# A change to a kernel

A Trainium2 kernel in Tile for eight cores. Each change is traced through the code before it is run; then its result is given, and at the end why.

## The inputs

From the reference program:

~~~python
D_MODEL = 1024
BATCH = 1
SEQ = 512
DEPTH = 1
ATTN_HEADS = 8
ATTN_HEAD_DIM = 64
ATTN_WIDTH = ATTN_HEADS * ATTN_HEAD_DIM
HGRN_HEADS = 8
HGRN_HEAD_DIM = 64
HGRN_WIDTH = HGRN_HEADS * HGRN_HEAD_DIM
MIX_WIDTH = ATTN_WIDTH + HGRN_WIDTH
IN_SIZES = (ATTN_WIDTH, ATTN_WIDTH, ATTN_WIDTH, HGRN_WIDTH, HGRN_WIDTH, HGRN_WIDTH, HGRN_WIDTH)
IN_WIDTH = sum(IN_SIZES)
MOBA_BLOCK = 256
MOBA_TOPK = 3
Q_BLOCK = 64
HGRN_CHUNK = 64
N_BUCKETS = 32
MAX_DISTANCE = 128
N_GROUPS = 4
EXPERTS_PER_GROUP = 4
N_EXPERTS = N_GROUPS * EXPERTS_PER_GROUP
EXPERT_TOPK = 2
D_EXPERT = 512
LN_EPS = 1e-5
RMS_EPS = 1e-6
DEEPNORM_ALPHA = (2.0 * DEPTH) ** 0.25
DEEPNORM_BETA = (8.0 * DEPTH) ** -0.25
kernel_name = 'hybrid_moba_hgrn2_hiermoe_deepnorm'
_drawn_inputs = setup_float32
def setup_float32(seed: int = 0) -> dict:
    key = jax.random.key(0)
    ks = jax.random.split(key, 20)
    f32 = jnp.float32
    nrm = lambda k, shape: jax.random.normal(k, shape, f32)
    beta = DEEPNORM_BETA
    col_scale = jnp.concatenate([jnp.full((s,), sc, f32) for s, sc in
                                 zip(IN_SIZES, (1.0, 1.0, beta, 1.0, 1.0, beta, 1.0))])
    return {
        'x': nrm(ks[0], (BATCH, SEQ, D_MODEL)),
        'w_in': nrm(ks[1], (DEPTH, D_MODEL, IN_WIDTH)) * D_MODEL ** -0.5 * col_scale,
        't5_bias': nrm(ks[2], (N_BUCKETS, ATTN_HEADS)) * 0.5,
        'hgrn_lb_logits': nrm(ks[3], (DEPTH + 1, HGRN_WIDTH)) * 0.5,
        'hgrn_norm_w': 1.0 + 0.01 * nrm(ks[4], (DEPTH, HGRN_WIDTH)),
        'w_o': nrm(ks[5], (DEPTH, MIX_WIDTH, D_MODEL)) * MIX_WIDTH ** -0.5 * beta,
        'ln1_g': 1.0 + 0.01 * nrm(ks[6], (DEPTH, D_MODEL)),
        'ln1_b': 0.01 * nrm(ks[7], (DEPTH, D_MODEL)),
        'w_group': nrm(ks[8], (DEPTH, D_MODEL, N_GROUPS)) * D_MODEL ** -0.5,
        'b_group': 0.01 * nrm(ks[9], (DEPTH, N_GROUPS)),
        'w_expert': nrm(ks[10], (DEPTH, N_GROUPS, D_MODEL, EXPERTS_PER_GROUP)) * D_MODEL ** -0.5,
        'b_expert': 0.01 * nrm(ks[11], (DEPTH, N_GROUPS, EXPERTS_PER_GROUP)),
        'w_gate': nrm(ks[12], (DEPTH, N_EXPERTS, D_MODEL, D_EXPERT)) * D_MODEL ** -0.5,
        'w_up': nrm(ks[13], (DEPTH, N_EXPERTS, D_MODEL, D_EXPERT)) * D_MODEL ** -0.5,
        'w_down': nrm(ks[14], (DEPTH, N_EXPERTS, D_EXPERT, D_MODEL)) * D_EXPERT ** -0.5 * beta,
        'ln2_g': 1.0 + 0.01 * nrm(ks[15], (DEPTH, D_MODEL)),
        'ln2_b': 0.01 * nrm(ks[16], (DEPTH, D_MODEL)),
    }
def setup_float32(seed=0):
    import zlib
    import numpy as np
    out = dict(_drawn_inputs(seed))
    spreads = {}
    factors = {'t5_bias': 3.17,
     'hgrn_lb_logits': 2.69,
     'hgrn_norm_w': 8.0,
     'ln1_g': 4.435,
     'ln1_b': 4.144,
     'b_group': 8.0,
     'b_expert': 8.0,
     'ln2_g': 5.722,
     'ln2_b': 5.715}
    for name, (base, spread) in spreads.items():
        noise = np.random.default_rng([zlib.crc32(name.encode()), seed]).standard_normal(out[name].shape)
        drawn = base * np.exp(spread * noise) if base else spread * noise
        out[name] = jnp.asarray(drawn.astype(out[name].dtype))
    for name, factor in factors.items():
        out[name] = (out[name] * factor).astype(out[name].dtype)
    return out
def setup_inputs():
    return {k: jnp.asarray(v).astype(jnp.bfloat16) for k, v in setup_float32(0).items()}
~~~

## The kernel

This version passes the check below. Parts that the changes do not touch are left out, as marked.

~~~python
import math
import numpy as np
import ml_dtypes
from contextlib import ExitStack
from concourse import mybir
import concourse.bass as bass
BF = mybir.dt.bfloat16
F16 = mybir.dt.float16
F32 = mybir.dt.float32
U8 = mybir.dt.uint8
ACT = mybir.ActivationFunctionType
ALU = mybir.AluOpType
AX = mybir.AxisListType
ALPHA = 2.0 ** 0.25
LN_EPS = 1e-5
RMS_EPS = 1e-6
GROUPS = [list(range(8))]
C8 = ("core_a", "core_b", "hbm")
def input_shard_spec():
    return {
        "t5_bias": (None, C8),
        "hgrn_lb_logits": (None, C8),
        "hgrn_norm_w": (None, C8),
        "w_gate": (None, C8, None, None),
        "w_up": (None, C8, None, None),
        "w_down": (None, C8, None, None),
    }
def _buckets(n):
    n = np.maximum(n, 0)
    nf = np.maximum(n, 1).astype(np.float32)
    large = 16 + (np.log(nf / np.float32(16)) / np.float32(math.log(8.0)) * np.float32(16)).astype(np.int32)
    return np.where(n < 16, n, np.minimum(large, 31))
def _consts():
    i = np.arange(128)
    r, c = i[:, None], i[None, :]
    cols = {}
    parts = []
    pos = 0
    def put(name, a):
        nonlocal pos
        cols[name] = (pos, pos + a.shape[1])
        parts.append(np.asarray(a, np.float32))
        pos += a.shape[1]
    def level(h):
        blk = (c // (2 * h)) * 2 * h
        ref = blk + h - 1
        return np.where(c > ref, (r > ref) & (r <= c), (r > c) & (r <= ref)) * 1.0
    put("ident", (r == c) * 1.0)
    mid = (c // 32) * 32 + 15
    diag = ((r > mid) & (r <= c)) * 1.0 - ((r > c) & (r <= mid)) * 1.0
# ... lines 51 to 54 left out
    put("ustrict", (r < c) * 1.0)
    put("iota", np.broadcast_to(c, (128, 128)) * 1.0)
    put("pair", (r % 64 == c % 64) / 1024.0)
    tt = np.zeros((128, 4, 64))
    for t in range(4):
        tt[:, t] = (np.arange(64)[None, :] == (r % 16) * 4 + t)
    put("blk64", (r // 64 == c // 64) / 64.0)
    put("sel", tt.reshape(128, 256))
    m = np.arange(640)
    dist = 511 - m
# ... lines 65 to 70 left out
    bf = ml_dtypes.bfloat16
    return cols, np.concatenate(parts, 1).astype(bf), oh.astype(bf), maskd
def kernel(tc, ins, outs):
    nc = tc.nc
# ... lines 75 to 78 left out
    rdram = nc.dram_tensor("rbias_scratch", [1, 640], BF)
    NOSYNC = mybir.DependencyInfo(mybir.DependencyClass.NoSync, mybir.DependencyReason.DATA)
    SYNC = mybir.DependencyInfo(mybir.DependencyClass.Sync, mybir.DependencyReason.DATA)
    with ExitStack() as st:
        sb = st.enter_context(tc.sbuf_pool(name="sb", bufs=1))
# ... lines 84 to 86 left out
        def T(shape, dt, name, tag=None):
            return sb.tile(shape, dt, name=name, tag=tag or name)
        cnt = [0]
        def PS(shape, dt=F32, pool="A"):
            cnt[0] += 1
            return pools[pool].tile(shape, dt, name="ps%s%d" % (pool, cnt[0]), tag="ps" + pool)
        mm = nc.tensor.matmul
        act = nc.scalar.activation
        V_, G_ = nc.vector, nc.gpsimd
        def tts(out, a, b, op, eng=V_):
            eng.tensor_tensor(out, a, b, op=op)
        def tsc(out, a, s1, op0, s2=None, op1=None, eng=V_):
            if op1 is None:
                eng.tensor_scalar(out, a, s1, None, op0=op0)
            else:
                eng.tensor_scalar(out, a, s1, s2, op0=op0, op1=op1)
        def stt(out, a, s, b, op0, op1, eng=V_, **kw):
            eng.scalar_tensor_tensor(out, a, s, b, op0=op0, op1=op1, **kw)
        nc.scalar.preload_act_table_set("natural_log_exp_and_others")
        cst = T([128, cnp.shape[1]], BF, "cst")
        cs = lambda n: cst[:, cols[n][0]:cols[n][1]]
        nc.scalar.dma_start(out=cst[:, 0:128], in_=ctab[:, 0:128])
        xs = T([128, 4, 1024], BF, "xs", "g0")
        xsrc = ins["x"][0].rearrange("(t p) d -> p t d", p=128)
        nc.scalar.dma_start(out=xs[:, 0, :], in_=xsrc[:, 0, :])
        nc.scalar.dma_start(out=xs[:, 1, :], in_=xsrc[:, 1, :])
# ... lines 113 to 117 left out
        V_.memset(warm[:], 0.0)
        nc.sync.dma_start(out=oh[:], in_=otab[:, :])
        nc.sync.dma_start(out=tb[0:32, :], in_=ins["t5_bias"][:, :])
        pid = nc.sync.partition_id()
        w = T([128, 8, 7, 64], BF, "w", "g2")
        wsrc = ins["w_in"][0].rearrange("(k p) (j h c) -> p k j h c", p=128, j=7, h=8)
        spq = [None]
        def SP(out, in_):
            d = nc.sync.dma_start(out=out, in_=in_)
            if spq[0] is not None:
                tc.add_manual_dep(d.ins, spq[0].ins.name, NOSYNC, reason="order")
            spq[0] = d
            return d
        def load_w(dst, src):
            SP(w[:, :, dst, :], wsrc[:, :, src, bass.ds(pid, 1), :].rearrange("p k h c -> p k (h c)"))
        AQ, AK, HQ, HF, HG, HI, AV = [slice(64 * i, 64 * i + 64) for i in range(7)]
# ... lines 134 to 141 left out
        prow = T([3, 128], BF, "prow")
        G_.dma_start(out=prow[0:2, :], in_=bass.AP(ins["hgrn_lb_logits"][:, :].tensor, 0, [[64, 2], [0, 2], [1, 64]]))
        G_.dma_start(out=prow[2:3, :], in_=bass.AP(ins["hgrn_norm_w"][:, :].tensor, 0, [[64, 1], [0, 2], [1, 64]]))
        lnr = T([16, 128], BF, "lnr")
        wrr = T([40, 128, 4], BF, "wrr")
        maskd = T([128, 2, 128], U8, "maskd")
        G_.dma_start(out=lnr[0:8, :], in_=ins["ln1_g"][0].rearrange("(c p) -> c p", p=128))
        G_.dma_start(out=lnr[8:16, :], in_=ins["ln1_b"][0].rearrange("(c p) -> c p", p=128))
        G_.dma_start(out=wrr[0:8], in_=ins["w_group"][0].rearrange("(c p) g -> c p g", p=128))
        G_.dma_start(out=wrr[8:40], in_=ins["w_expert"][0].rearrange("g (c p) e -> (g c) p e", p=128))
        G_.dma_start(out=maskd[:], in_=mtab[:, :, :])
        front = st.enter_context(ExitStack())
        front.enter_context(tc.manual_schedule(engines={mybir.EngineType.PE}))
        ident = cs("ident")
# ... lines 156 to 158 left out
        for _ in range(7):
# ... lines 160 to 175 left out
        wo = T([128, 8, 1024], BF, "wo")
# ... lines 177 to 186 left out
        lnb = T([128, 4, 512], BF, "lnb")
        for i, n in enumerate(("ln1_g", "ln1_b", "ln2_g", "ln2_b")):
            SP(lnb[:, i, :], bass.AP(ins[n][:, :].tensor, 0, [[512, 2], [0, 64], [1, 512]]))
        wg = T([128, 2, 8, 512], BF, "wg")
        wu = T([128, 2, 8, 512], BF, "wu")
        wd = T([128, 2, 4, 1024], BF, "wd")
        def load_e(tile, name, e):
            return SP(tile[:, e], ins[name][0, e].rearrange("(k p) f -> p k f", p=128))
        load_e(wg, "w_gate", 0)
# ... lines 196 to 217 left out
        psQ = PS([128, 256])
        def proj_feat(out, cs_):
            for k in range(8):
                for h in range(2):
                    mm(out[64 * h:64 * h + 64, :], lhsT=wv[:, k, cs_], rhs=xT[:, k, 256 * h:256 * h + 256], start=(k == 0), stop=(k == 7))
# ... lines 223 to 248 left out
        GW = T([128, 8, 20], F32, "GW")
        tts(GW[:], wrf[:], lnc[:, 0:8].unsqueeze(2).to_broadcast([128, 8, 20]), ALU.mult, eng=G_)
        GH = T([128, 8, 3, 20], F16, "GH")
# ... lines 252 to 266 left out
        psV = PS([128, 4, 128])
        def proj_v(t):
            for k in range(8):
                mm(psV[:, t, :], lhsT=xT[:, k, t * 128:(t + 1) * 128], rhs=wv[:, k, 320:448], start=(k == 0), stop=(k == 7))
# ... lines 271 to 283 left out
        D = [PS([128, 512]) for _ in range(2)]
# ... lines 285 to 295 left out
        def att_scores(i):
            n = 128 * (i + 1)
            ps = PS([128, 512], pool="B")
            mm(ps[:, 0:n], lhsT=aqT[:, 128 * i:128 * i + 128], rhs=akT[:, 0:n], start=True, stop=False)
            mm(ps[:, 0:n], lhsT=cs("flip"), rhs=wr[:, 512 - n:512], start=False, stop=True)
            nm = T([128, 1], F32, "nm%d" % i)
            V_.tensor_reduce(nm[:], ps[:, 0:n], axis=AX.X, op=ALU.max, negate=True)
            P = T([128, 512], BF, "P%d" % i)
            act(P[:, 0:n], ps[:, 0:n], ACT.Exp, bias=nm[:, 0:1], accum_out=rs[:, i:i + 1])
            V_.reciprocal(rs[:, 4 + i:5 + i], rs[:, i:i + 1])
            tsc(P[:, 0:n], P[:, 0:n], rs[:, 4 + i:5 + i], ALU.mult)
            Pt.append(P)
        PT = T([128, 4, 512], BF, "PT")
        def att_transpose(i):
            pt = PS([128, 4, 128], BF, "B")
            for j in range(i + 1):
                nc.tensor.transpose(pt[:, j, :], Pt[i][:, 128 * j:128 * j + 128], ident)
            V_.tensor_copy(PT[:, 0:i + 1, 128 * i:128 * i + 128], pt[:, 0:i + 1, :])
# ... lines 314 to 323 left out
        WGA = T([128, 8, 32], F16, "WGA")
        with tc.collective(replica_groups=GROUPS, shared_outs=[WGA[:]], sems=1) as cc:
            (rsem,) = cc.sems
            inc = cc.remote_dma_broadcast_einops(WGA[:], WGo[:], remote_sem=rsem, repeat="R p f -> S p R f")
            cc.wait_inc(rsem, inc, acquire=[WGA[:]])
        att_scores(1)
        V = T([128, 4, 64], F32, "V")
        Va = T([128, 4, 64], BF, "Va")
        E = T([128, 2, 512], F32, "E")
# ... lines 333 to 353 left out
        AA = T([128, 2, 3, 128], F32, "AA")
# ... lines 355 to 370 left out
        ones = T([128, 128], BF, "ones")
# ... lines 372 to 380 left out
        for u in range(2):
            mm(dq[64:128, u, :], lhsT=gT[:, u, 0, hi_], rhs=pre, start=True, stop=False)
            mm(dq[64:128, u, :], lhsT=gT[:, u, 1, hi_], rhs=pre, start=False, stop=(u == 0))
            if u == 1:
                mm(dq[64:128, u, :], lhsT=gT[:, 0, 0, hi_], rhs=ones[:], start=False, stop=False)
                mm(dq[64:128, u, :], lhsT=gT[:, 0, 1, hi_], rhs=ones[:], start=False, stop=True)
        kt = T([128, 2, 64], F32, "kt")
        tts(kt[:], gT[:, :, 0, lo_], gT[:, :, 1, lo_], ALU.add, eng=G_)
        act(kt[:], kt[:], ACT.Exp)
        tsc(kt[:], kt[:], -1.0, ALU.mult, 1.0, ALU.add, eng=G_)
        ekt = T([128, 2, 64], F32, "ekt")
        act(ekt[:], dk, ACT.Exp)
        eqh = T([128, 2, 128], F32, "eqh")
        act(eqh[64:128], dq[64:128], ACT.Exp)
        kht = T([128, 2, 128], F32, "kht")
        G_.memset(kht[:], 0.0)
        tts(kht[:, :, 64:128], kt[:], ekt[:], ALU.mult, eng=G_)
        qh = T([128, 2, 128], F32, "qh")
        tts(qh[64:128], qs[64:128], eqh[64:128], ALU.mult, eng=G_)
        psG = PS([128, 256])
        proj_feat(psG, HG)
        sg = T([128, 256], F32, "sgate")
        act(sg[:], psG[:], ACT.Exp, scale=-1.0)
        act(sg[:], sg[:], ACT.Ln, bias=1.0)
        act(sg[:], sg[:], ACT.Exp, scale=-1.0)
        att_transpose(0)
        for h in range(2):
            Ah = AA[:, h, 0:3:2, :]
            V_.copy_predicated(Ah, maskd[:], pa[h][:, 0:2, :])
            for b in range(2):
                act(Ah[64 * b:64 * b + 32, :, 64 * b + 32:64 * b + 64], pa[h][64 * b:64 * b + 32, 2:4, 64 * b + 32:64 * b + 64], ACT.Copy)
            act(Ah[0:64, :, 64:128], pb[h][0:64, 0:2, 64:128], ACT.Copy)
            act(AA[:, h, 1, :], pb[h][:, 2, :], ACT.Copy)
        pidp = G_.partition_id()
        xmy = T([128, 8, 64], BF, "xmy")
        G_.tensor_copy(xmy[:], xT[:].rearrange("p k (s q) -> p k s q", s=8)[:, :, bass.ds(pidp, 1), :].rearrange("p k s q -> p k (s q)"))
        onesh = T([128, 64], F16, "onesh")
        G_.memset(onesh[:], 1.0)
        pgw = PS([64, 100], pool="C")
        for k in range(8):
            mm(pgw[:, 0:60], lhsT=onesh[:], rhs=GH[:, k].rearrange("p i e -> p (i e)"), start=(k == 0), stop=(k == 7))
# ... lines 422 to 425 left out
        ngws = T([64, 20], F32, "ngws")
        tts(ngws[:], gx[:, 0:20], gx[:, 20:40], ALU.add, eng=G_)
        tsc(ngws[:], ngws[:], -1.0, ALU.mult, eng=G_)
        bws = T([64, 20], F32, "bws")
        tts(bws[:], gx[:, 40:60], brb[:], ALU.add, eng=G_)
        lgx = T([64, 20], F32, "lgx")
        tts(lgx[:], gx[:, 60:80], gx[:, 80:100], ALU.add, eng=G_)
        tsc(lgx[:], lgx[:], ALPHA, ALU.mult, eng=G_)
        def keep_warm(n, rhs, pool="B"):
            p = PS([128, 512], pool=pool)
            for _ in range(n):
                mm(p[:, 0:rhs.shape[-1]], lhsT=warm[:, 0:128], rhs=rhs, start=True, stop=True)
        pairf = T([128, 128], F32, "pairf")
        G_.tensor_copy(pairf[:], cs("pair"))
        att_scores(2)
        att_transpose(1)
# ... lines 442 to 445 left out
        S0 = T([128, 64], F32, "S0")
        act(S0[64:128, :], pS0[64:128, :], ACT.Copy)
        po = PS([128, 256])
        for h in range(2):
            mm(po[hs[h], :], lhsT=V[:, 2 * h, :], rhs=AA[:, h, 0:2].rearrange("p b t -> p (b t)"), start=True, stop=False)
        for h in range(2):
            mm(po[hs[h], 128:256], lhsT=V[:, 2 * h + 1, :], rhs=AA[:, h, 2], start=False, stop=(h == 0))
        mm(po[64:128, :], lhsT=S0[64:128, :], rhs=qh[64:128].rearrange("p u t -> p (u t)"), start=False, stop=True)
        sq = T([128, 256], BF, "sq")
        act(sq[:], po[:], ACT.Square)
        ow = T([128, 256], F32, "ow")
        stt(ow[:], po[:], nwc, sg[:], ALU.mult, ALU.mult)
        att_transpose(2)
        pss = PS([128, 256])
        mm(pss[:], lhsT=cs("blk64"), rhs=sq[:], start=True, stop=True)
        epsr = T([128, 2], F32, "epsr")
        G_.memset(epsr[:, 0:1], RMS_EPS)
        G_.memset(epsr[:, 1:2], LN_EPS)
        epsc = epsr[:, 1:2]
        ri = T([128, 256], F32, "ri")
        act(ri[:], pss[:], ACT.Ln, bias=epsr[:, 0:1])
        act(ri[:], ri[:], ACT.Exp, scale=-0.5)
        FT = T([128, 512], F16, "FT")
        tts(FT[64:128, 256:512], ow[hi_, :], ri[hi_, :], ALU.mult, eng=G_)
        tts(FT[64:128, 0:256], ow[lo_, :], ri[lo_, :], ALU.mult)
        att_transpose(3)
        paT = PS([64, 512], pool="C")
        for i in range(4):
            for j in range(i + 1):
                mm(paT[:, 128 * i:128 * i + 128], lhsT=Va[:, j, :], rhs=PT[:, j, 128 * i:128 * i + 128], start=(j == 0), stop=(j == i))
        act(FT[0:64, :], paT[:], ACT.Copy)
        keep_warm(9, warm[:])
        RX = T([128, 8, 64], F16, "RX")
        with tc.collective(replica_groups=GROUPS, shared_outs=[RX[:]], sems=1) as cc:
            (rsem,) = cc.sems
            inc = cc.remote_dma_broadcast_einops(RX[:], FT[:].rearrange("p (s f) -> p s f", s=8), remote_sem=rsem, rearrange="R p S f -> S p R f")
            tr1 = cc.last_trigger
            cc.wait_inc(rsem, inc, acquire=[RX[:]])
        d = load_e(wu, "w_up", 0)
        tc.add_manual_dep(d.ins, tr1.ins.name, SYNC, reason="hold")
        pl = PS([64, 20])
# ... lines 487 to 489 left out
        for h in range(8):
            for b in range(2):
                mm(pm[64 * b:64 * b + 64, :], lhsT=RX[:, h, :], rhs=wo[:, h, 512 * b:512 * b + 512], start=(h == 0), stop=(h == 7))
        def residual_stats(z, x, p, name):
            sq_ = T([128, 512], F32, name + "q", "sqz")
            s_ = T([128, 4], F32, name + "s")
            for b in range(2):
                sl = slice(256 * b, 256 * b + 256)
                stt(z[:, sl], x[:, sl], ALPHA, p[:, sl], ALU.mult, ALU.add, accum_out=s_[:, 2 * b:2 * b + 1])
                act(sq_[:, sl], z[:, sl], ACT.Square, accum_out=s_[:, 2 * b + 1:2 * b + 2])
            pst = PS([128, 2])
            for b in range(2):
                mm(pst[:], lhsT=pairf[:], rhs=s_[:, 2 * b:2 * b + 2], start=(b == 0), stop=(b == 1))
            a = T([128, 5], F32, name + "a")
            V_.tensor_copy(a[:, 0:2], pst[:])
            stt(a[:, 2:3], a[:, 0:1], a[:, 0:1], a[:, 1:2], ALU.mult, ALU.subtract)
            act(a[:, 3:4], a[:, 2:3], ACT.Ln, bias=epsc, scale=-1.0)
            act(a[:, 3:4], a[:, 3:4], ACT.Exp, scale=-0.5)
            stt(a[:, 4:5], a[:, 0:1], -1.0, a[:, 3:4], ALU.mult, ALU.mult)
            return a[:, 0:1], a[:, 3:4], a[:, 4:5]
        z = T([128, 512], F32, "z")
        lg = T([64, 20], F32, "lg")
        tts(lg[:], pl[:], lgx[:], ALU.add)
        mean, rstd, nmr = residual_stats(z, xo_, pm, "l1")
        stt(lg[:], ngws[:], mean[0:64], lg[:], ALU.mult, ALU.add)
        stt(lg[:], lg[:], rstd[0:64], bws[:], ALU.mult, ALU.add)
        sm = T([64, 16], F32, "sm")
        V_.tensor_reduce(sm[:, 0:1], lg[:, 0:4], axis=AX.X, op=ALU.max)
        gm = T([64, 4], F32, "gm")
        tsc(gm[:], lg[:, 0:4], sm[:, 0:1], ALU.subtract)
        ge = T([64, 4], F32, "ge")
        act(ge[:], gm[:], ACT.Exp, accum_out=sm[:, 1:2])
        pen = T([64, 4], F32, "pen")
        tsc(pen[:], gm[:], 0.0, ALU.is_lt, -1e30, ALU.mult)
        el = T([64, 16], F32, "el")
        tts(el[:].rearrange("p (g e) -> p g e", g=4), lg[:, 4:20].rearrange("p (g e) -> p g e", g=4), pen[:].unsqueeze(2).to_broadcast([64, 4, 4]), ALU.add)
        m8 = T([64, 8], F32, "m8")
        V_.max(m8[:], el[:])
        ed = T([64, 17], F32, "ed")
        tsc(ed[:, 0:16], el[:], m8[:, 0:1], ALU.subtract)
        tts(ed[:, 16:17], m8[:, 1:2], m8[:, 0:1], ALU.subtract)
        ee = T([64, 17], F32, "ee")
        le = act(ee[:], ed[:], ACT.Exp)
        tsc(sm[:, 3:4], ee[:, 16:17], 1.0, ALU.add, sm[:, 1:2], ALU.mult)
        V_.reciprocal(sm[:, 4:5], sm[:, 3:4])
        comb = T([64, 16], F32, "comb")
        tsc(comb[:], el[:], m8[:, 1:2], ALU.is_ge, sm[:, 4:5], ALU.mult)
        tts(comb[:], comb[:], ee[:, 0:16], ALU.mult)
        x1 = T([128, 512], F32, "x1")
        x1bs = [T([128, 256], BF, "x1b%d" % i) for i in range(2)]
        x1t = T([128, 512], F32, "x1t")
        CA = T([128, 4, 16], F32, "CA")
        XA = T([128, 4, 1024], BF, "XA")
        qa, qb = slice(0, 256), slice(256, 512)
        act(x1t[:, qa], z[:, qa], ACT.Identity, scale=rstd, bias=nmr)
        tts(x1t[:, qa], x1t[:, qa], lnb[:, 0, qa], ALU.mult)
        tts(x1bs[0][:], x1t[:, qa], lnb[:, 1, qa], ALU.add)
        la = act(x1t[:, qb], z[:, qb], ACT.Identity, scale=rstd, bias=nmr)
        tts(x1t[:, qb], x1t[:, qb], lnb[:, 0, qb], ALU.mult, eng=G_)
        tts(x1bs[1][:], x1t[:, qb], lnb[:, 1, qb], ALU.add, eng=G_)
        keep_warm(12, x1bs[0][:])
        with tc.collective(replica_groups=GROUPS, shared_outs=[CA[:], XA[:]], sems=3) as cc:
            r0, r1, r2 = cc.sems
            for r, q in ((r1, 0), (r2, 1)):
                i1 = 0
                for b in range(2):
                    o = 512 * b + 256 * q
                    i1 += cc.remote_dma_broadcast_einops(
                        XA[:, :, o:o + 256], x1bs[q][64 * b:64 * b + 64, :].rearrange_multi_partition("(p t) f -> p t f", t=4), remote_sem=r,
                        repeat="R p t f -> S (R p) t f")
            tr2 = cc.last_trigger
            i0 = cc.remote_dma_broadcast_einops(
                CA[:], comb[:].rearrange_multi_partition("(p t) f -> p t f", t=4), remote_sem=r0,
                repeat="R p t f -> S (R p) t f")
            cc.wait_inc(r0, i0, acquire=[CA[:]])
            cm = T([128, 4, 2], F32, "cm")
            G_.tensor_copy(cm[:], CA[:].rearrange("p t (s e) -> p t s e", e=2)[:, :, bass.ds(pidp, 1), :].rearrange("p t s e -> p t (s e)"))
            cc.wait_inc(r1, i1, acquire=[XA[:, :, 0:256], XA[:, :, 512:768]])
            cc.wait_inc(r2, i1, acquire=[XA[:, :, 256:512], XA[:, :, 768:1024]])
        for tile, n, e in ((wg, "w_gate", 1), (wu, "w_up", 1), (wd, "w_down", 0), (wd, "w_down", 1)):
            d = load_e(tile, n, e)
            tc.add_manual_dep(d.ins, tr2.ins.name, SYNC, reason="hold")
        tl = nc.scalar.preload_act_table_set("silu_and_others")
        for i in (la, le):
            tc.add_manual_dep(tl.ins, i.ins.name, NOSYNC, reason="table")
        tts(x1[:, qa], x1t[:, qa], lnb[:, 1, qa], ALU.add, eng=G_)
        tts(x1[:, qb], x1t[:, qb], lnb[:, 1, qb], ALU.add, eng=G_)
        mk = T([128, 4, 2], BF, "mk")
        tsc(mk[:], cm[:], 0.0, ALU.is_gt)
        pp_ = PS([128, 4, 2])
        ppf = pp_[:].rearrange("p t e -> p (t e)")
        mkf = mk[:].rearrange("p t e -> p (t e)")
        mm(ppf, lhsT=cs("ustrict"), rhs=mkf, start=True, stop=False, skip_group_check=True)
        for dd in range(1, 4):
            mm(ppf[:, 2 * dd:8], lhsT=ones[:], rhs=mkf[:, 0:8 - 2 * dd], start=False, stop=(dd == 3), skip_group_check=True)
        po_ = T([128, 8], F32, "po_")
        tsc(po_[:], mkf, -10000.0, ALU.mult, 10000.0, ALU.add)
        tts(po_[:], po_[:], ppf, ALU.add)
        Pm = T([128, 4, 2, 128], BF, "Pm")
        Pw = T([128, 4, 2, 128], BF, "Pw")
        cmf = cm[:].rearrange("p t e -> p (t e)")
        for t in range(4):
            for e in range(2):
                j = 2 * t + e
                tsc(Pm[:, t, e, :], cs("iota"), po_[:, j:j + 1], ALU.is_equal, eng=(G_ if j >= 6 else V_))
        for t in range(4):
            for e in range(2):
                j = 2 * t + e
                tsc(Pw[:, t, e, :], cs("iota"), po_[:, j:j + 1], ALU.is_equal, cmf[:, j:j + 1], ALU.mult)
        xg = T([128, 8, 256], BF, "xg")
        for i2, c2 in enumerate((0, 2, 1, 3)):
            p = PS([128, 2, 256], pool="B")
            for cc_ in range(2):
                c = 2 * c2 + cc_
                for t in range(4):
                    mm(p[:, cc_, :], lhsT=XA[:, t, 128 * c:128 * c + 128], rhs=Pm[:, t].rearrange("p e s -> p (e s)"), start=(t == 0), stop=(t == 3))
            if i2 % 2 == 0:
                V_.tensor_copy(xg[:, 2 * c2:2 * c2 + 2, :], p[:])
            else:
                act(xg[:, 2 * c2:2 * c2 + 2, :], p[:], ACT.Copy)
        PTs = T([128, 2, 512], BF, "PTs")
        for e in range(2):
            p = PS([128, 512], BF, "C")
            for t in range(4):
                nc.tensor.transpose(p[:, 128 * t:128 * t + 128], Pw[:, t, e, :], ident)
            act(PTs[:, e, :], p[:], ACT.Copy)
        hT = []
        for e in range(2):
            pg = PS([128, 4, 128])
            pu = PS([128, 4, 128])
            for m in range(4):
                for k in range(8):
                    mm(pg[:, m, :], lhsT=wg[:, e, k, 128 * m:128 * m + 128], rhs=xg[:, k, 128 * e:128 * e + 128], start=(k == 0), stop=(k == 7))
            for m in range(4):
                for k in range(8):
                    mm(pu[:, m, :], lhsT=wu[:, e, k, 128 * m:128 * m + 128], rhs=xg[:, k, 128 * e:128 * e + 128], start=(k == 0), stop=(k == 7))
            sg = T([128, 4, 128], F32, "sg%d" % e)
            lsl = act(sg[:], pg[:], ACT.Silu)
            h_ = T([128, 4, 128], BF, "hT%d" % e)
            tts(h_[:], sg[:], pu[:], ALU.mult)
            hT.append(h_)
        tl = nc.scalar.preload_act_table_set("natural_log_exp_and_others")
        tc.add_manual_dep(tl.ins, lsl.ins.name, NOSYNC, reason="table")
        ysl = T([128, 2, 1024], BF, "ysl")
        yt = T([128, 4, 1024], BF, "yt", "g0")
        YR = T([128, 4, 1024], BF, "YR")
        for b in range(2):
            sl = slice(512 * b, 512 * b + 512)
            for e in range(2):
                py = PS([128, 512], pool="B")
                for m in range(4):
                    mm(py[:], lhsT=hT[e][:, m, :], rhs=wd[:, e, m, sl], start=(m == 0), stop=(m == 3))
                if e == 0:
                    V_.tensor_copy(ysl[:, e, sl], py[:])
                else:
                    act(ysl[:, e, sl], py[:], ACT.Copy)
        for t in range(4):
            for b in range(2):
                sl = slice(512 * b, 512 * b + 512)
                p = PS([128, 512])
                for e in range(2):
                    mm(p[:], lhsT=PTs[:, e, 128 * t:128 * t + 128], rhs=ysl[:, e, sl], start=(e == 0), stop=(e == 1))
                if b == 0:
                    V_.tensor_copy(yt[:, t, sl], p[:])
                else:
                    act(yt[:, t, sl], p[:], ACT.Copy)
        with tc.collective(replica_groups=GROUPS, shared_outs=[YR[:]], sems=4) as cc:
            for t in range(4):
                i1 = cc.remote_dma_broadcast_einops(YR[:, t, :], yt[:, t, :], remote_sem=cc.sems[t],
                                                    rearrange="R (S q) f -> S (R q) f")
            for t in range(4):
                cc.wait_inc(cc.sems[t], i1, acquire=[YR[:, t, :]])
        pys = PS([128, 512])
        sel = cs("sel").rearrange("p (t o) -> p t o", t=4)
        for t in range(4):
            for b in range(2):
                mm(pys[64 * b:64 * b + 64, :], lhsT=sel[:, t, :], rhs=YR[:, t, 512 * b:512 * b + 512], start=(t == 0), stop=(t == 3))
        z2 = T([128, 512], F32, "z2", "z")
        _, rstd2, nmr2 = residual_stats(z2, x1, pys, "l2")
        xo = T([128, 512], BF, "xo")
        tsc(z2[:, qa], z2[:, qa], rstd2, ALU.mult, nmr2, ALU.add)
        tts(z2[:, qa], z2[:, qa], lnb[:, 2, qa], ALU.mult)
        tts(xo[:, qa], z2[:, qa], lnb[:, 3, qa], ALU.add)
        act(z2[:, qb], z2[:, qb], ACT.Identity, scale=rstd2, bias=nmr2)
        tts(z2[:, qb], z2[:, qb], lnb[:, 2, qb], ALU.mult, eng=G_)
        tts(xo[:, qb], z2[:, qb], lnb[:, 3, qb], ALU.add)
        front.close()
        XO = T([128, 4, 1024], BF, "XO", "g1")
        osrc = outs[0][0].rearrange("(p t) d -> p t d", p=128)
        with tc.collective(replica_groups=GROUPS, shared_outs=[XO[:]], sems=2) as cc:
            for b in range(2):
                i1 = cc.remote_dma_broadcast_einops(
                    XO[:, :, 512 * b:512 * b + 512], xo[64 * b:64 * b + 64, :].rearrange_multi_partition("(p t) f -> p t f", t=4), remote_sem=cc.sems[b],
                    repeat="R p t f -> S (R p) t f")
            for b in range(2):
                cc.wait_inc(cc.sems[b], i1, acquire=[XO[:, :, 512 * b:512 * b + 512]])
        for b in range(2):
            eng = nc.sync if b == 0 else nc.scalar
            eng.dma_start(out=osrc[:, :, 512 * b:512 * b + 512], in_=XO[:, :, 512 * b:512 * b + 512])
~~~

## The check

Each version is built for the chip and then run in the instruction-level simulator with its race detector on. The run must end, and the outputs must be finite and agree with the reference within bounds. A version can fail by a data race, a semaphore race, a deadlock, NaN or inf, wrong values, a read of memory that it has not written, or a refusal by the build. The simulator fills memory that was never written with NaN and refuses most reads of bytes that still belong to an earlier tile. Tile gives a tile its slot at its first write; tiles of one tag take their slots in the order in which the code first writes them, while other ready work may be reordered; a deadlock over slots is found when the kernel is built.

## Change 1, to the kernel above

~~~diff
--- before.py
+++ after.py
@@ -14,6 +14,9 @@
 ALPHA = 2.0 ** 0.25
 LN_EPS = 1e-5
 RMS_EPS = 1e-6
+CAP = 112
+LIMIT = CAP
+SLOW = 128
 GROUPS = [list(range(8))]
 C8 = ("core_a", "core_b", "hbm")
 def input_shard_spec():
@@ -514,27 +517,24 @@
         stt(lg[:], ngws[:], mean[0:64], lg[:], ALU.mult, ALU.add)
         stt(lg[:], lg[:], rstd[0:64], bws[:], ALU.mult, ALU.add)
         sm = T([64, 16], F32, "sm")
-        V_.tensor_reduce(sm[:, 0:1], lg[:, 0:4], axis=AX.X, op=ALU.max)
-        gm = T([64, 4], F32, "gm")
-        tsc(gm[:], lg[:, 0:4], sm[:, 0:1], ALU.subtract)
+        V_.tensor_reduce(sm[:, 0:1], lg[:, 0:4], axis=AX.X, op=ALU.max, negate=True)
+        pen = T([64, 4], F32, "pen")
+        tsc(pen[:], lg[:, 0:4], sm[:, 0:1], ALU.add, 0.0, ALU.is_lt)
         ge = T([64, 4], F32, "ge")
-        act(ge[:], gm[:], ACT.Exp, accum_out=sm[:, 1:2])
-        pen = T([64, 4], F32, "pen")
-        tsc(pen[:], gm[:], 0.0, ALU.is_lt, -1e30, ALU.mult)
+        act(ge[:], lg[:, 0:4], ACT.Exp, bias=sm[:, 0:1], accum_out=sm[:, 1:2])
         el = T([64, 16], F32, "el")
-        tts(el[:].rearrange("p (g e) -> p g e", g=4), lg[:, 4:20].rearrange("p (g e) -> p g e", g=4), pen[:].unsqueeze(2).to_broadcast([64, 4, 4]), ALU.add)
+        g44 = lambda a: a.rearrange("p (g e) -> p g e", g=4)
+        stt(g44(el[:]), pen[:].unsqueeze(2).to_broadcast([64, 4, 4]), -1e30, g44(lg[:, 4:20]), ALU.mult, ALU.add)
         m8 = T([64, 8], F32, "m8")
         V_.max(m8[:], el[:])
-        ed = T([64, 17], F32, "ed")
-        tsc(ed[:, 0:16], el[:], m8[:, 0:1], ALU.subtract)
-        tts(ed[:, 16:17], m8[:, 1:2], m8[:, 0:1], ALU.subtract)
-        ee = T([64, 17], F32, "ee")
-        le = act(ee[:], ed[:], ACT.Exp)
-        tsc(sm[:, 3:4], ee[:, 16:17], 1.0, ALU.add, sm[:, 1:2], ALU.mult)
-        V_.reciprocal(sm[:, 4:5], sm[:, 3:4])
+        tsc(sm[:, 2:3], m8[:, 0:1], -1.0, ALU.mult)
+        ee = T([64, 16], F32, "ee")
+        le = act(ee[:], el[:], ACT.Exp, bias=sm[:, 2:3])
+        num = T([64, 16], F32, "num")
+        stt(num[:], el[:], m8[:, 1:2], ee[:], ALU.is_ge, ALU.mult, accum_out=sm[:, 3:4])
+        tts(sm[:, 4:5], sm[:, 3:4], sm[:, 1:2], ALU.mult)
         comb = T([64, 16], F32, "comb")
-        tsc(comb[:], el[:], m8[:, 1:2], ALU.is_ge, sm[:, 4:5], ALU.mult)
-        tts(comb[:], comb[:], ee[:, 0:16], ALU.mult)
+        tsc(comb[:], num[:], sm[:, 4:5], ALU.divide)
         x1 = T([128, 512], F32, "x1")
         x1bs = [T([128, 256], BF, "x1b%d" % i) for i in range(2)]
         x1t = T([128, 512], F32, "x1t")
@@ -550,17 +550,20 @@
         keep_warm(12, x1bs[0][:])
         with tc.collective(replica_groups=GROUPS, shared_outs=[CA[:], XA[:]], sems=3) as cc:
             r0, r1, r2 = cc.sems
-            for r, q in ((r1, 0), (r2, 1)):
+            def send_x(r, q):
                 i1 = 0
                 for b in range(2):
                     o = 512 * b + 256 * q
                     i1 += cc.remote_dma_broadcast_einops(
                         XA[:, :, o:o + 256], x1bs[q][64 * b:64 * b + 64, :].rearrange_multi_partition("(p t) f -> p t f", t=4), remote_sem=r,
                         repeat="R p t f -> S (R p) t f")
-            tr2 = cc.last_trigger
+                return i1
+            i1 = send_x(r1, 0)
             i0 = cc.remote_dma_broadcast_einops(
                 CA[:], comb[:].rearrange_multi_partition("(p t) f -> p t f", t=4), remote_sem=r0,
                 repeat="R p t f -> S (R p) t f")
+            send_x(r2, 1)
+            tr2 = cc.last_trigger
             cc.wait_inc(r0, i0, acquire=[CA[:]])
             cm = T([128, 4, 2], F32, "cm")
             G_.tensor_copy(cm[:], CA[:].rearrange("p t (s e) -> p t s e", e=2)[:, :, bass.ds(pidp, 1), :].rearrange("p t s e -> p t (s e)"))
@@ -574,6 +577,8 @@
             tc.add_manual_dep(tl.ins, i.ins.name, NOSYNC, reason="table")
         tts(x1[:, qa], x1t[:, qa], lnb[:, 1, qa], ALU.add, eng=G_)
         tts(x1[:, qb], x1t[:, qb], lnb[:, 1, qb], ALU.add, eng=G_)
+        mka = T([128, 4, 16], BF, "mka")
+        tsc(mka[:], CA[:], 0.0, ALU.is_gt, eng=G_)
         mk = T([128, 4, 2], BF, "mk")
         tsc(mk[:], cm[:], 0.0, ALU.is_gt)
         pp_ = PS([128, 4, 2])
@@ -582,107 +587,160 @@
         mm(ppf, lhsT=cs("ustrict"), rhs=mkf, start=True, stop=False, skip_group_check=True)
         for dd in range(1, 4):
             mm(ppf[:, 2 * dd:8], lhsT=ones[:], rhs=mkf[:, 0:8 - 2 * dd], start=False, stop=(dd == 3), skip_group_check=True)
+        pc = PS([1, 16], pool="C")
+        for t in range(4):
+            mm(pc[:], lhsT=ones[:, 0:1], rhs=mka[:, t, :], start=(t == 0), stop=(t == 3))
+        nmax = T([1, 1], mybir.dt.int32, "nmax")
         po_ = T([128, 8], F32, "po_")
         tsc(po_[:], mkf, -10000.0, ALU.mult, 10000.0, ALU.add)
         tts(po_[:], po_[:], ppf, ALU.add)
-        Pm = T([128, 4, 2, 128], BF, "Pm")
-        Pw = T([128, 4, 2, 128], BF, "Pw")
         cmf = cm[:].rearrange("p t e -> p (t e)")
-        for t in range(4):
+        def one_hots(out, n, po, weighted, engs):
+            for t in range(4):
+                for e in range(2):
+                    j = 2 * t + e
+                    io = cs("iota")[:, 0:n]
+                    if weighted:
+                        tsc(out[:, t, e, :], io, po[:, j:j + 1], ALU.is_equal, cmf[:, j:j + 1], ALU.mult, eng=engs[j])
+                    else:
+                        tsc(out[:, t, e, :], io, po[:, j:j + 1], ALU.is_equal, eng=engs[j])
+        def gather(xg, Pm, n):
+            for i2, c2 in enumerate((0, 2, 1, 3)):
+                p = PS([128, 2, 2 * n], pool="B")
+                for cc_ in range(2):
+                    c = 2 * c2 + cc_
+                    for t in range(4):
+                        mm(p[:, cc_, :], lhsT=XA[:, t, 128 * c:128 * c + 128], rhs=Pm[:, t].rearrange("p e s -> p (e s)"), start=(t == 0), stop=(t == 3))
+                if i2 % 2 == 0:
+                    V_.tensor_copy(xg[:, 2 * c2:2 * c2 + 2, :], p[:])
+                else:
+                    act(xg[:, 2 * c2:2 * c2 + 2, :], p[:], ACT.Copy)
+        def slot_weights(Pw, n, name):
+            PTs = T([n, 2, 512], BF, name)
             for e in range(2):
-                j = 2 * t + e
-                tsc(Pm[:, t, e, :], cs("iota"), po_[:, j:j + 1], ALU.is_equal, eng=(G_ if j >= 6 else V_))
-        for t in range(4):
-            for e in range(2):
-                j = 2 * t + e
-                tsc(Pw[:, t, e, :], cs("iota"), po_[:, j:j + 1], ALU.is_equal, cmf[:, j:j + 1], ALU.mult)
-        xg = T([128, 8, 256], BF, "xg")
-        for i2, c2 in enumerate((0, 2, 1, 3)):
-            p = PS([128, 2, 256], pool="B")
-            for cc_ in range(2):
-                c = 2 * c2 + cc_
+                p = PS([128, 512], BF, "C")
                 for t in range(4):
-                    mm(p[:, cc_, :], lhsT=XA[:, t, 128 * c:128 * c + 128], rhs=Pm[:, t].rearrange("p e s -> p (e s)"), start=(t == 0), stop=(t == 3))
-            if i2 % 2 == 0:
-                V_.tensor_copy(xg[:, 2 * c2:2 * c2 + 2, :], p[:])
-            else:
-                act(xg[:, 2 * c2:2 * c2 + 2, :], p[:], ACT.Copy)
-        PTs = T([128, 2, 512], BF, "PTs")
-        for e in range(2):
-            p = PS([128, 512], BF, "C")
-            for t in range(4):
-                nc.tensor.transpose(p[:, 128 * t:128 * t + 128], Pw[:, t, e, :], ident)
-            act(PTs[:, e, :], p[:], ACT.Copy)
-        hT = []
-        for e in range(2):
-            pg = PS([128, 4, 128])
-            pu = PS([128, 4, 128])
-            for m in range(4):
-                for k in range(8):
-                    mm(pg[:, m, :], lhsT=wg[:, e, k, 128 * m:128 * m + 128], rhs=xg[:, k, 128 * e:128 * e + 128], start=(k == 0), stop=(k == 7))
-            for m in range(4):
-                for k in range(8):
-                    mm(pu[:, m, :], lhsT=wu[:, e, k, 128 * m:128 * m + 128], rhs=xg[:, k, 128 * e:128 * e + 128], start=(k == 0), stop=(k == 7))
-            sg = T([128, 4, 128], F32, "sg%d" % e)
+                    nc.tensor.transpose(p[0:n, 128 * t:128 * t + 128], Pw[:, t, e, :], ident)
+                act(PTs[:, e, :], p[0:n, :], ACT.Copy)
+            return PTs
+        def gate_up(xg, n, e, name):
+            pg = PS([128, 4, n])
+            pu = PS([128, 4, n])
+            for out, wt in ((pg, wg), (pu, wu)):
+                for m in range(4):
+                    for i, k in enumerate((0, 1, 4, 5, 2, 3, 6, 7)):
+                        mm(out[:, m, :], lhsT=wt[:, e, k, 128 * m:128 * m + 128], rhs=xg[:, k, n * e:n * e + n], start=(i == 0), stop=(i == 7))
+            sg = T([128, 4, n], F32, name + "g")
             lsl = act(sg[:], pg[:], ACT.Silu)
-            h_ = T([128, 4, 128], BF, "hT%d" % e)
+            h_ = T([128, 4, n], BF, name)
             tts(h_[:], sg[:], pu[:], ALU.mult)
-            hT.append(h_)
-        tl = nc.scalar.preload_act_table_set("natural_log_exp_and_others")
-        tc.add_manual_dep(tl.ins, lsl.ins.name, NOSYNC, reason="table")
-        ysl = T([128, 2, 1024], BF, "ysl")
+            return h_, lsl
+        def down(hT, n, ysl):
+            for b in range(2):
+                sl = slice(512 * b, 512 * b + 512)
+                for e in range(2):
+                    py = PS([128, 512], pool="B")
+                    for m in range(4):
+                        mm(py[0:n, :], lhsT=hT[e][:, m, :], rhs=wd[:, e, m, sl], start=(m == 0), stop=(m == 3))
+                    if e == 0:
+                        V_.tensor_copy(ysl[:, e, sl], py[0:n, :])
+                    else:
+                        act(ysl[:, e, sl], py[0:n, :], ACT.Copy)
+        Pm = T([128, 4, 2, CAP], BF, "Pm")
+        one_hots(Pm, CAP, po_, False, [V_] * 6 + [G_] * 2)
+        V_.tensor_reduce(nmax[:], pc[:], axis=AX.X, op=ALU.max)
+        xg = T([128, 8, 2 * CAP], BF, "xg")
+        gather(xg, Pm, CAP)
+        front.close()
+        nval = nc.values_load(nmax[:], min_val=0, max_val=512)
         yt = T([128, 4, 1024], BF, "yt", "g0")
         YR = T([128, 4, 1024], BF, "YR")
-        for b in range(2):
-            sl = slice(512 * b, 512 * b + 512)
+        def fast():
+            Pw = T([128, 4, 2, CAP], BF, "Pw")
+            one_hots(Pw, CAP, po_, True, [V_] * 8)
+            hT = []
             for e in range(2):
-                py = PS([128, 512], pool="B")
-                for m in range(4):
-                    mm(py[:], lhsT=hT[e][:, m, :], rhs=wd[:, e, m, sl], start=(m == 0), stop=(m == 3))
+                h_, lsl = gate_up(xg, CAP, e, "hT%d" % e)
+                hT.append(h_)
                 if e == 0:
-                    V_.tensor_copy(ysl[:, e, sl], py[:])
-                else:
-                    act(ysl[:, e, sl], py[:], ACT.Copy)
-        for t in range(4):
+                    PTs = slot_weights(Pw, CAP, "PTs")
+            tl = nc.scalar.preload_act_table_set("natural_log_exp_and_others")
+            tc.add_manual_dep(tl.ins, lsl.ins.name, NOSYNC, reason="table")
+            ysl = T([CAP, 2, 1024], BF, "ysl")
+            down(hT, CAP, ysl)
+            for t in range(4):
+                for b in range(2):
+                    sl = slice(512 * b, 512 * b + 512)
+                    p = PS([128, 512])
+                    for e in range(2):
+                        mm(p[:], lhsT=PTs[:, e, 128 * t:128 * t + 128], rhs=ysl[:, e, sl], start=(e == 0), stop=(e == 1))
+                    if b == 0:
+                        V_.tensor_copy(yt[:, t, sl], p[:])
+                    else:
+                        act(yt[:, t, sl], p[:], ACT.Copy)
+            finish()
+        def slow():
+            n = SLOW
+            Pm2 = T([128, 4, 2, n], BF, "Pm2", "Pm")
+            Pw2 = T([128, 4, 2, n], BF, "Pw2", "Pw")
+            xg2 = T([128, 8, 2 * n], BF, "xg2", "xg")
+            for i in range(4):
+                one_hots(Pm2, n, po_, False, [V_] * 8)
+                one_hots(Pw2, n, po_, True, [V_] * 8)
+                gather(xg2, Pm2, n)
+                PTs = slot_weights(Pw2, n, "PTs")
+                hT = [gate_up(xg2, n, e, "hT%d" % e)[0] for e in range(2)]
+                ysl = T([n, 2, 1024], BF, "ysl")
+                down(hT, n, ysl)
+                for t in range(4):
+                    for b in range(2):
+                        sl = slice(512 * b, 512 * b + 512)
+                        p = PS([128, 512])
+                        for e in range(2):
+                            mm(p[:], lhsT=PTs[:, e, 128 * t:128 * t + 128], rhs=ysl[:, e, sl], start=(e == 0), stop=(e == 1))
+                        if i == 0:
+                            V_.tensor_copy(yt[:, t, sl], p[:])
+                        else:
+                            tts(yt[:, t, sl], yt[:, t, sl], p[:], ALU.add)
+                if i < 3:
+                    tsc(po_[:], po_[:], -float(n), ALU.add)
+            finish()
+        def finish():
+            with tc.collective(replica_groups=GROUPS, shared_outs=[YR[:]], sems=4) as cc:
+                for t in range(4):
+                    i1 = cc.remote_dma_broadcast_einops(YR[:, t, :], yt[:, t, :], remote_sem=cc.sems[t],
+                                                        rearrange="R (S q) f -> S (R q) f")
+                for t in range(4):
+                    cc.wait_inc(cc.sems[t], i1, acquire=[YR[:, t, :]])
+            pys = PS([128, 512])
+            sel = cs("sel").rearrange("p (t o) -> p t o", t=4)
+            for t in range(4):
+                for b in range(2):
+                    mm(pys[64 * b:64 * b + 64, :], lhsT=sel[:, t, :], rhs=YR[:, t, 512 * b:512 * b + 512], start=(t == 0), stop=(t == 3))
+            z2 = T([128, 512], F32, "z2", "z")
+            _, rstd2, nmr2 = residual_stats(z2, x1, pys, "l2")
+            xo = T([128, 512], BF, "xo")
+            tsc(z2[:, qa], z2[:, qa], rstd2, ALU.mult, nmr2, ALU.add)
+            tts(z2[:, qa], z2[:, qa], lnb[:, 2, qa], ALU.mult)
+            tts(xo[:, qa], z2[:, qa], lnb[:, 3, qa], ALU.add)
+            act(z2[:, qb], z2[:, qb], ACT.Identity, scale=rstd2, bias=nmr2)
+            tts(z2[:, qb], z2[:, qb], lnb[:, 2, qb], ALU.mult, eng=G_)
+            tts(xo[:, qb], z2[:, qb], lnb[:, 3, qb], ALU.add)
+            XO = T([128, 4, 1024], BF, "XO", "g1")
+            osrc = outs[0][0].rearrange("(p t) d -> p t d", p=128)
+            with tc.collective(replica_groups=GROUPS, shared_outs=[XO[:]], sems=2) as cc:
+                for b in range(2):
+                    i1 = cc.remote_dma_broadcast_einops(
+                        XO[:, :, 512 * b:512 * b + 512], xo[64 * b:64 * b + 64, :].rearrange_multi_partition("(p t) f -> p t f", t=4), remote_sem=cc.sems[b],
+                        repeat="R p t f -> S (R p) t f")
+                for b in range(2):
+                    cc.wait_inc(cc.sems[b], i1, acquire=[XO[:, :, 512 * b:512 * b + 512]])
             for b in range(2):
-                sl = slice(512 * b, 512 * b + 512)
-                p = PS([128, 512])
-                for e in range(2):
-                    mm(p[:], lhsT=PTs[:, e, 128 * t:128 * t + 128], rhs=ysl[:, e, sl], start=(e == 0), stop=(e == 1))
-                if b == 0:
-                    V_.tensor_copy(yt[:, t, sl], p[:])
-                else:
-                    act(yt[:, t, sl], p[:], ACT.Copy)
-        with tc.collective(replica_groups=GROUPS, shared_outs=[YR[:]], sems=4) as cc:
-            for t in range(4):
-                i1 = cc.remote_dma_broadcast_einops(YR[:, t, :], yt[:, t, :], remote_sem=cc.sems[t],
-                                                    rearrange="R (S q) f -> S (R q) f")
-            for t in range(4):
-                cc.wait_inc(cc.sems[t], i1, acquire=[YR[:, t, :]])
-        pys = PS([128, 512])
-        sel = cs("sel").rearrange("p (t o) -> p t o", t=4)
-        for t in range(4):
-            for b in range(2):
-                mm(pys[64 * b:64 * b + 64, :], lhsT=sel[:, t, :], rhs=YR[:, t, 512 * b:512 * b + 512], start=(t == 0), stop=(t == 3))
-        z2 = T([128, 512], F32, "z2", "z")
-        _, rstd2, nmr2 = residual_stats(z2, x1, pys, "l2")
-        xo = T([128, 512], BF, "xo")
-        tsc(z2[:, qa], z2[:, qa], rstd2, ALU.mult, nmr2, ALU.add)
-        tts(z2[:, qa], z2[:, qa], lnb[:, 2, qa], ALU.mult)
-        tts(xo[:, qa], z2[:, qa], lnb[:, 3, qa], ALU.add)
-        act(z2[:, qb], z2[:, qb], ACT.Identity, scale=rstd2, bias=nmr2)
-        tts(z2[:, qb], z2[:, qb], lnb[:, 2, qb], ALU.mult, eng=G_)
-        tts(xo[:, qb], z2[:, qb], lnb[:, 3, qb], ALU.add)
-        front.close()
-        XO = T([128, 4, 1024], BF, "XO", "g1")
-        osrc = outs[0][0].rearrange("(p t) d -> p t d", p=128)
-        with tc.collective(replica_groups=GROUPS, shared_outs=[XO[:]], sems=2) as cc:
-            for b in range(2):
-                i1 = cc.remote_dma_broadcast_einops(
-                    XO[:, :, 512 * b:512 * b + 512], xo[64 * b:64 * b + 64, :].rearrange_multi_partition("(p t) f -> p t f", t=4), remote_sem=cc.sems[b],
-                    repeat="R p t f -> S (R p) t f")
-            for b in range(2):
-                cc.wait_inc(cc.sems[b], i1, acquire=[XO[:, :, 512 * b:512 * b + 512]])
-        for b in range(2):
-            eng = nc.sync if b == 0 else nc.scalar
-            eng.dma_start(out=osrc[:, :, 512 * b:512 * b + 512], in_=XO[:, :, 512 * b:512 * b + 512])
+                eng = nc.sync if b == 0 else nc.scalar
+                eng.dma_start(out=osrc[:, :, 512 * b:512 * b + 512], in_=XO[:, :, 512 * b:512 * b + 512])
+        with tc.If(nval > LIMIT) as cmp:
+            with tc.manual_schedule(engines={mybir.EngineType.PE}):
+                slow()
+        with cmp.Else():
+            with tc.manual_schedule(engines={mybir.EngineType.PE}):
+                fast()
~~~

### Trace

1. Hunks in diff order:
   - Constants `CAP = 112`, `LIMIT = CAP`, `SLOW = 128`.
   - The router: `sm` columns 0 to 4, `pen`, `ge`, `el`, `ee`, new `num`, `comb` by divide.
   - Send order: x half 0 on `r1`, `CA` on `r0`, x half 1 on `r2`; `tr2` moves to the end.
   - New `mka` [128,4,16] on GpSimd.
   - `pc` [1,16] in PSUM pool C, `nmax` int32 [1,1], helper functions, `Pm` and `xg` at width 112, an earlier `front.close()`, and `values_load`.
   - `If`/`Else` with `slow()` and `fast()`, each ending in `finish()`. Tags met by both include `Pm`, `Pw`, `xg`, `PTs`, `ysl`, `hT0`, `hT1`, `z`, `sqz`, `g1`.

2. Router values. `sm[:,0:1]` is now minus the group maximum. `pen` = (lg − max) < 0 gives 1 for a losing group and 0 for the winner. `stt(... -1e30, g44(lg[:, 4:20]), ALU.mult, ALU.add)` leaves the winner's four logits unchanged and puts the others near −1e30. `act(ge[:], ..., bias=sm[:, 0:1])` computes exp(lg − max), as before. `ee` is exp(el − m8[0]), and its masked entries underflow to 0.

3. Normaliser. `num` is (el ≥ m8[1])·ee, so two entries survive, 1 and exp(m8[1] − m8[0]). With a summing `accum_out`, column 3 is 1 + exp(m8[1] − m8[0]), the old `ee[:,16:17] + 1`. Multiplied by column 1 and used as the divisor, it gives the old `comb`. Does `accum_out` sum when op1 is mult? The only earlier use has op1 = add, so the printed code does not settle it; the Trainium skill does not say. If it multiplied, column 3 would be 0 and 0/0 would follow. This stays a small risk, not a finding. Each column of `sm` is written before it is read: 0 by the reduce, 1 by `ge`, 2 by the scale, 3 by `num`, 4 by the product.

4. Sends. `i1 = send_x(r1, 0)` adds two broadcasts. `send_x(r2, 1)` discards its return, and r2 waits on `i1`. Both calls send two slices of [64 rows, 256], so the increments are equal. The three semaphores stay separate, one per payload, so no increment of one can satisfy another's wait. `tr2` is still the trigger of the last x send, which now comes after the `CA` send, so the expert weight loads are held slightly differently but still behind a trigger in this collective.

5. `mka` reads `CA` after `cc.wait_inc(r0, i0, acquire=[CA[:]])`, on GpSimd, from SBUF: legal. `pc` takes four matmuls with M=1, N=16, start at t=0 and stop at t=3. Counts are at most 512, exact in fp32. `tensor_reduce(nmax[:], pc[:])` is a VectorE read of PSUM and an SBUF write; the maximum is an integer, so the int32 conversion loses nothing. Can cores branch differently? `CA` is every token's full 16-column weight table on every core, so `nmax` is the maximum over all experts and identical everywhere. The collectives inside the branches therefore meet their peers.

6. Shapes at 112. The gather PSUM tile is 2·224·4 = 1792 bytes, inside a 2048-byte bank. `pg` and `pu` are 4·112·4 = 1792 bytes. Within a bank, each m or `cc_` group closes before the next opens, on disjoint columns, so the bit clearing by a new start does not break an open sum. The transpose writes `p[0:n, ...]` for [128,112] input, giving 112 rows; `PTs` has 112 partitions, `ysl` has 112, and the combine contracts over 112. All match. `SLOW` = 128 gives 2·256·4 = 2048 bytes, one full bank.

7. Slow arithmetic. At i=0, `po_` holds slots 0 upward and iota matches 0..127. After each of the first three trips `tsc(po_[:], po_[:], -float(n), ALU.add)` shifts by 128; at i=3 original slots 384..511 match. Non-members start at 10000 or more and end above 9600, so never match. `yt` is copied on trip 0 and added into on trips 1 to 3. Four windows cover 512 tokens. In fast, `nval` ≤ 112 keeps every slot inside iota 0..111. Values hold on either side.

8. Slots under shared tags, in code order, with `bufs=1` for pool `sb`. Tag `Pm`: `Pm` is written and read by `gather(xg, Pm, CAP)` before the branch, with no reader in `fast()`. `Pm2`, first written in slow, waits only for that gather, and closes there.

9. Tag `Pw`: `slow()` is traced first, as the `If` body. `Pw2` is first written there and last read by `slot_weights` on trip 3. The `Pw` of `fast()` comes afterwards. The same holds for `PTs`, `ysl`, `hT0`, `hT1` and `XO`: each earlier tile's last access precedes the next one's first write in code order. Inside slow, `PTs` of trip 1 waits for trip 0's combine matmuls, which come before it on TensorE. `z2` takes `z`'s slot after the two Identity activations on `z`.

10. Tag `xg`: does the pattern of step 8 carry over? `xg = T([128, 8, 2 * CAP], BF, "xg")` is first written by the gather before the branch. `xg2 = T([128, 8, 2 * n], BF, "xg2", "xg")` is first written by `gather(xg2, Pm2, n)` on trip 0 of `slow()`. The readers of `xg` are `gate_up(xg, CAP, e, "hT%d" % e)` for e = 0 and 1, inside `fast()`, the `Else` body, traced after slow. So the earlier tile of a one-slot tag still has readers in code after the later tile's first write.

11. Following it: a tile's release depends on all its accessors, so `xg` is released only after the `gate_up` matmuls of the `Else`. `xg2` needs that slot in the `If`, a discrete block that precedes the `Else`. The first evacuation copy in slow waits for a release that can be placed only after the `Else`, and the `Else` cannot be placed until the `If` is complete. The PE's manual order cannot alter this, since slow's own `gate_up(xg2, ...)` must follow the copy. At run time only one branch executes, so the overwrite would be harmless; but the slot is assigned at build. Only a builder that treats the two bodies as alternatives when releasing would avoid it, and no printed line shows that.

12. Remaining places. `yt` (tag `g0`) and `YR` are single tiles used in both branches, with no second allocation. `x1`, `cmf`, `po_` and `lnb` are written before the branch. `nmax` is written before `values_load`. `slow()` loads no table around Silu or the later Ln/Exp explicitly. By the Trainium skill's page "ScalarE: Activation LUTs", a back-end pass inserts a load before each activation that needs one, so that closes without a wrong-table read.

13. Weighing: step 11 concerns the build itself and would be met before any simulated value, whichever branch the data selects. Step 3's accumulation and the builder's treatment of alternative branches remain uncertain. The forecast is a slot deadlock on tag `xg` found at build; if the builder does release across alternatives, the kernel should otherwise agree with the reference.

Verdict before the run: it deadlocks (chance of passing: 39 in 100).

### Result

The version deadlocked.

~~~text
concourse.bass_interp.DeadlockException: Deadlock detected!
Tile xg2_857 (needed by I-883, InstTensorCopy from kernel.py::615) is waiting for a slot of tag 'xg' of pool 'sb' (bufs=1); all of that tag's slots are held by xg_794.
Tile psB53_904 (needed by I-905, InstMatmult from kernel.py::613) is waiting for a slot of tag 'psB' of pool 'ppb' (bufs=3); all of that tag's slots are held by psB50_874, psB51_884, psB52_894.
If the tiles on a line above must be live at the same time, raise bufs= for their tag or give some of them another tag.
Core 0, ins I-906, InstMatmult from kernel.py::613 deadlocked waiting for instruction I-905, InstMatmult from kernel.py::613 to start in instruction I-906
Core 0, ins I-907, InstMatmult from kernel.py::613 deadlocked waiting for instruction I-906, InstMatmult from kernel.py::613 to start in instruction I-907
Core 0, ins I-912, InstMatmult from kernel.py::613 deadlocked waiting for instruction I-911, InstMatmult from kernels/tile_own_e
~~~

## Trying a fix

Steps 10 and 11 found it: `xg_794` still holds the one slot of tag 'xg' when `xg2_857` needs it for copy I-883. The psB53_904 line, needed by I-905, follows: evacuation stalls. The output is cut. `xg2` needs separate storage; `fast()` still reads `xg`.

~~~diff
--- before.py
+++ after.py
@@ -684,5 +684,5 @@
             Pm2 = T([128, 4, 2, n], BF, "Pm2", "Pm")
             Pw2 = T([128, 4, 2, n], BF, "Pw2", "Pw")
-            xg2 = T([128, 8, 2 * n], BF, "xg2", "xg")
+            xg2 = T([128, 8, 2 * n], BF, "xg2")
             for i in range(4):
                 one_hots(Pm2, n, po_, False, [V_] * 8)
~~~

With its own tag, `xg2` no longer waits for readers in the other arm, so its copies can free the 'psB' tiles. It adds 8·256·2 = 4096 bytes per partition; the printed large tiles leave likely room, though left-out lines prevent a full total. `Pm` and `z` have no old readers inside an arm. Reuse between arms of `Pw`, `PTs` and `XO`, and the summing `accum_out`, remain smaller risks. Chance of passing: 81 in 100.

The patched version stopped with an error in the simulator.

~~~text
concourse.bass_interp.WorkerFailure: Worker process crashed during simulation: 1 (exit code 1), 2 (exit code 1), 3 (exit code 1), 4 (exit code 1), 5 (exit code 1), 6 (exit code 1), 7 (exit code 1), 8 (exit code 1)
Worker 1 raised NotImplementedError: DVE TensorScalarPtr wait:S[DVE_88]>=72 out=[dt.float32@comb_720_set:[[16, 64], [1, 16]]] in=[dt.float32@num_717_set:[[16, 64], [1, 16]], dt.float32@sm_704_set+4:[[16, 64], [1, 1]]] op0=AluOpType.divide reverse0=False op1=AluOpType.bypass reverse1=False apply_transpose=False is_tensor_scalar_addr=False is_scalar_tensor_tensor=False is_tensor_tensor_scan=False negate_second_output=False  update:S[DVE_88]++1 layer=timed_kernel: divide has no VectorE implementation on trn2 (neuron-cc rejects it); use GpSimd
(The other workers' errors are in this exception's `raised`, and on stderr.)
~~~

### A second try, on top of the first

The slot deadlock is gone: this build reached the simulator, where a second fault that it had hidden shows. Worker 1 names a VectorE TensorScalarPtr writing `comb_720` from `num_717` and `sm_704`+4 with divide, for which trn2's VectorE has no implementation. That is `tsc(comb[:], num[:], sm[:, 4:5], ALU.divide)`, whose default engine is `V_`; change 1 brought it in, and the same line runs on every core. Its divisor is the product of the accumulated column 3 and column 1. A repair has to supply the same quotient by supported operations. The message suggests GpSimd; `V_.reciprocal` followed by a multiply keeps `comb` on its engine and uses two operations that this kernel already passed with. Column 5 of `sm` is unused in the printed lines. No other printed line divides.

~~~diff
--- before.py
+++ after.py
@@ -535,5 +535,6 @@
         tts(sm[:, 4:5], sm[:, 3:4], sm[:, 1:2], ALU.mult)
         comb = T([64, 16], F32, "comb")
-        tsc(comb[:], num[:], sm[:, 4:5], ALU.divide)
+        V_.reciprocal(sm[:, 5:6], sm[:, 4:5])
+        tsc(comb[:], num[:], sm[:, 5:6], ALU.mult)
         x1 = T([128, 512], F32, "x1")
         x1bs = [T([128, 256], BF, "x1b%d" % i) for i in range(2)]
~~~

The reciprocal replaces the unsupported divide, and its column is written before the multiply reads it. The divisor is at least 1 when `accum_out` sums, so the quotient stays finite, and rounding differs only slightly. The simulator has not yet shown that summing, the int32 `nmax`, the runtime branch or the collectives inside its arms; any could hold a further fault. The known failure is closed, so passing is likelier than not. Chance of passing: 77 in 100.

The patched version passed the check.

The first patched run shows that the tag edit alone clears the deadlock. The second passes with both edits; the patched version was not run on a chip. The patch cures both faults, giving up 3584 bytes per partition and the single divide instruction. The first try's "adds 8·256·2 = 4096 bytes" is wrong: the shared slot already had the 4096 bytes of its larger tile, so separate tags add only the 8·224·2 = 3584 bytes of `xg`. Which arm ran is not shown, so the values of the other arm stay unproven. "No other printed line divides" is too wide: `_buckets` and `_consts` divide on the host; no other printed engine instruction does.

## Why change 1 failed

A tile waits while all slots of its tag are held; the message states this. The `Else` supplies the rest: its reads of `xg` keep the slot held while the `If` is placed. The original kernel had one `xg` tile and no branch.

The second rule is the first patched run's message: VectorE on trn2 has no divide. The original multiplied by a reciprocal.

On a chip. The build stops while the instructions are being ordered, so no program exists and nothing reaches a chip.

The trace in hindsight. The forecast of a deadlock was right. Steps 10 and 11 decided it.

Step 1 is false in "Tags met by both" for `Pm`: `fast()` touches no tile of that tag; `Pm` is used before the branch and `Pm2`, another tile of the tag, in `slow()`. Step 8 states this correctly.

The result settles the doubt left in step 11: the builder does not release `xg` as an alternative across arms. Step 3's doubt about `accum_out` with op1 = mult was a guess. The patched version keeps that `stt` line and agrees with the reference, which supports a sum.

The trace did not foresee the psB queue. Nor did it ask, in step 3, whether the engine of `comb` can divide, so step 13 was wrong that the kernel should otherwise agree with the reference.

To carry over. When a branch is added, look for a tile filled before it and still used in the `Else` or after the join: if such tiles hold all slots of their tag, another tile of that tag first written in the `If` waits for a release that comes only later. When an operation is new to the kernel, check too that its engine has it.
